# A change to a kernel

A Trainium2 kernel in raw Bass. Each change is traced through the code before it is run; then its result is given, and at the end why.

## The inputs

From the reference program:

~~~python
D_MODEL = 1024
BATCH = 1
SEQ = 256
DEPTH = 2
HEAD_DIM = 64
RET_DIM = D_MODEL // 4
RET_HEADS = RET_DIM // HEAD_DIM
RET_CHUNK = 128
SSD_DIM = D_MODEL // 2
SSD_HEADS = SSD_DIM // HEAD_DIM
SSD_GROUPS = 2
SSD_STATE = 64
SSD_CONV = 4
SSD_CHUNK = 128
SSD_CONV_DIM = SSD_DIM + 2 * SSD_GROUPS * SSD_STATE
SWA_DIM = D_MODEL // 4
SWA_HEADS = SWA_DIM // HEAD_DIM
SWA_KV_HEADS = 2
SWA_KV_DIM = SWA_KV_HEADS * HEAD_DIM
WINDOW = 128
REL_BUCKETS = 32
REL_MAX_DIST = WINDOW
MIX_DIM = RET_DIM + SSD_DIM + SWA_DIM
IN_SIZES = (RET_DIM, RET_DIM, RET_DIM, RET_DIM,
            SSD_DIM, SSD_CONV_DIM, SSD_HEADS,
            SWA_DIM, SWA_KV_DIM, SWA_KV_DIM)
IN_DIM = sum(IN_SIZES)
D_FF = 2816
N_EXPERTS = 8
TOP_K = 2
D_FF_EXPERT = 3584
N_DENSE = (DEPTH + 1) // 2
N_MOE = DEPTH // 2
DEEPNORM_ALPHA = (2 * DEPTH) ** 0.25
DEEPNORM_BETA = (8 * DEPTH) ** -0.25
LN_EPS = 1e-5
CHUNK = 64
N_MEM = 256
MLSTM_HEADS = 4
MLSTM_WIDTH = D_MODEL
QKV_BLOCK = 4
MLSTM_CONV = 4
def setup_inputs(seed=0):
    out = dict(first_inputs(seed))
    for name, value in second_inputs(seed + 1).items():
        if name != "x":
            out[name + "_2"] = value
    return out
def setup_inputs(seed=0):
    import zlib
    import numpy as np
    out = dict(_drawn_inputs(seed))
    spreads = {}
    factors = {'conv_b': 3.517,
     'ssd_norm_w': 2.783,
     'sinks': 7.304,
     'router_b': 4.965,
     'ml_conv_b_2': 3.308,
     'ml_norm_g_2': 6.043,
     'ml_skip_2': 8.0,
     'cv_ln_g_2': 4.883,
     'cv_ln_b_2': 5.718,
     'cv_b_pw_2': 3.518,
     'norm_x_2': 8.0,
     'norm_mem_2': 8.0,
     'norm_ffn_2': 2.706,
     'ffn_b_up_2': 2.691,
     'ffn_dw_b_2': 2.776,
     'final_norm_2': 2.786}
    for name, (base, spread) in spreads.items():
        noise = np.random.default_rng([zlib.crc32(name.encode()), seed]).standard_normal(out[name].shape)
        drawn = base * np.exp(spread * noise) if base else spread * noise
        out[name] = __import__('jax').numpy.asarray(drawn.astype(out[name].dtype))
    for name, factor in factors.items():
        out[name] = (out[name] * factor).astype(out[name].dtype)
    return out
~~~

## The kernel

This version passes the check below. Parts that the changes do not touch are left out, as marked.

~~~python
import math
import numpy as np
import concourse.bass as bass
from concourse import mybir
from contextlib import ExitStack
F32 = mybir.dt.float32
F32R = mybir.dt.float32r
I32 = mybir.dt.int32
ACT = mybir.ActivationFunctionType
ALU = mybir.AluOpType
AX = mybir.AxisListType.X
AP = bass.AP
D = 1024
S = 256
# ... lines 15 to 41 left out
    half = 32
# ... lines 43 to 78 left out
def u_blk(w, n0, n1, key, kc=4):
# ... lines 80 to 149 left out
    def up(self, *step):
        self.n += self.unit
        self.total = max(self.total, self.n)
        if step:
            assert self.at.setdefault(step, self.n) == self.n, step
        return self.sem, self.unit
# ... lines 156 to 172 left out
def emit_program(nc, ctx, A, out):
# ... lines 174 to 182 left out
    X1H, X1L = sb("X1H", [128, 8, 256], F32R), sb("X1L", [128, 8, 256], F32R)
    X2H, X2L = sb("X2H", [128, 8, 256], F32R), sb("X2L", [128, 8, 256], F32R)
    X = sb("X", [128, 2, D])
# ... lines 186 to 192 left out
    PS = ctx.enter_context(nc.psum_tensor("PS", [128, 8, 512], F32))
# ... lines 194 to 227 left out
    HSC, HSH = sm(8), sm(8)
# ... lines 229 to 237 left out
    hi, lo, used = sig("hi"), sig("lo"), sig("used")
    pe_fm, act_fm, dve_fm, act_ev, pe_tm = sig("pe_fm"), sig("act_fm"), sig("dve_fm"), sig("act_ev"), sig("pe_tm")
    pe_front, act_front, dve_front = sig("pe_front"), sig("act_front"), sig("dve_front")
    pe_ada, dve_ada = sig("pe_ada"), sig("dve_ada")
    pe_mix, act_mix, dve_mix, pool_mix = sig("pe_mix"), sig("act_mix"), sig("dve_mix"), sig("pool_mix")
    pe_res, act_res, dve_res = sig("pe_res"), sig("act_res"), sig("dve_res")
# ... lines 244 to 256 left out
    for names, r, src in rows:
# ... lines 258 to 281 left out
    def modc(l, part, c):
        return MOD[:, l, 8 * part + c:8 * part + c + 1]
    mem_cols, early_cols = nc.dram_tensor("scr_mem", [128, 2048], F32), nc.dram_tensor("scr_keys", [5, 128, 512], F32)
    plan = stream_plan(A, mem_cols[:].rearrange("p (c n) -> p c n", c=8))
    CH = {}
# ... lines 287 to 291 left out
    nth = {i: n for n, i in enumerate(halved)}
    moe_first, moe_last = CH["moe0g"][0], CH["moe7d"][-1]
    ring, slot_of, before, held = [0, 1], [], [], {}
    EARLY = {CH["in0dt"][0]: NRAW + 3, CH["in0x"][2]: NRAW + 4, CH["in0q"][0]: NRAW + 5}
# ... lines 296 to 317 left out
    def hi_of(i):
        return HI[:, nth[i] % NH, 0:size(i)].rearrange("p (c n) -> p c n", c=plan[i][1].shape[1])
    def lo_of(i):
        return LO[:, nth[i] % NH, 0:size(i)].rearrange("p (c n) -> p c n", c=plan[i][1].shape[1])
    cursor = {"hi": 0, "lo": 0}
    def load(s, i):
        if before[i] is not None:
            s.wait_ge(*(used if before[i] in whole else lo)(last_use.get(before[i], before[i])))
        elif slot_of[i] in (2, 3):
            s.wait_ge(*dve_ada("step", ADA1 - 1))
            s.wait_ge(*pe_ada("sum", 2))
        elif slot_of[i] == NRAW + 4:
# ... lines 330 to 337 left out
    def split_hi(a):
        n = cursor["hi"]
        cursor["hi"] += 1
        if n < len(halved):
            i = halved[n]
            a.wait_ge(*raw[slot_of[i]](i))
            if n >= NH:
                a.wait_ge(*used(halved[n - NH]))
            a.activation(HI[:, n % NH, 0:size(i)], raw_at(i), ACT.Copy).then_inc(*hi.up(i))
    def split_lo(v):
        m = cursor["lo"]
        cursor["lo"] += 1
        if m < len(halved):
# ... lines 351 to 353 left out
            v.tensor_tensor(LO[:, m % NH, 0:n], raw_at(i), HI[:, m % NH, 0:n].bitcast(F32), ALU.subtract).then_inc(
                *lo.up(i))
    def mm3(t, o, lh, ll, rh, rl, first, last):
        t.matmul(o, lh, rh, start=first, stop=False)
        t.matmul(o, lh, rl, start=False, stop=False)
        return t.matmul(o, ll, rh, start=False, stop=last)
    def mm_fm(t, i, bank, H, L, nb, kcs):
        w = plan[i][1].shape[2]
        m = min(w, 128)
        c, o = slice(m * nb, m * nb + m), PS[0:m, bank, 256 * nb:256 * nb + 256]
# ... lines 364 to 369 stand in the diff
            ts, ns = slice(128 * tt, 128 * tt + 128), slice(512 * nb, 512 * nb + 512)
            return mm3(t, PS[:, banks[2 * tt + nb], :], LH(c)[:, ts], LL(c)[:, ts], h[:, c, ns], l[:, c, ns],
                       first and c == 0, last and c == 1)
        if last:
            for q in range(4):
                piece(0, q // 2, q % 2)
# ... lines 376 to 383 left out
    def mm_down_pair(t, pair, LH, LL, banks, finished):
        for q in range(4):
            ts, ns = slice(128 * (q // 2), 128 * (q // 2) + 128), slice(512 * (q % 2), 512 * (q % 2) + 512)
            for n, i in enumerate(pair):
                for c in range(2):
                    z = mm3(t, PS[:, banks[q], :], LH(n, c)[:, ts], LL(n, c)[:, ts], hi_of(i)[:, c, ns], lo_of(i)[:, c, ns],
                            False, n + c == 2)
                if n == 0 and q == 3:
                    z.then_inc(*used.up(i))
# ... lines 393 to 395 left out
    def bank_done(key, q):
        return pe_tm(key, q) if q < 3 else used(CH[key][-1])
    def pe_gemm_fm(t, key, H, L, banks, ready):
        for j, i in enumerate(CH[key]):
            b, nbs = banks[j % len(banks)], max(1, plan[i][1].shape[2] // 128)
            t.wait_ge(*lo(i))
            if j >= len(banks):
                t.wait_ge(*act_ev(key, j - len(banks)))
# ... lines 404 to 412 stand in the diff
            z.then_inc(*used.up(i))
    def pe_gemm_tm(t, key, H, L, banks, ready, between=None):
        for j, i in enumerate(CH[key]):
            if between:
                between(j)
                if j == 3:
                    break
            t.wait_ge(*lo(i))
            t.wait_ge(*ready(j))
            if between and j == 2:
                t.wait_ge(*lo(CH[key][3]))
                t.wait_ge(*ready(3))
                mm_down_pair(t, CH[key][2:], lambda n, c: H[:, 4 + 2 * n + c, :], lambda n, c: L[:, 4 + 2 * n + c, :], banks,
                             key).then_inc(*used.up(CH[key][3]))
            else:
                mm_down(t, i, lambda c: H[:, 2 * j + c, :], lambda c: L[:, 2 * j + c, :], banks, j == 0, j == 3,
                        key).then_inc(*used.up(i))
    def pe_gemm_blk(t, key, j, H, L, banks, ready):
        i = CH[key][j]
        t.wait_ge(*lo(i))
        t.wait_ge(*ready(2 * j + 1))
        for c in range(4):
            for tt in range(2):
                ts, kc = slice(128 * tt, 128 * tt + 128), 4 * j + c
                z = mm3(t, PS[:, banks[tt], :], H[:, kc, ts], L[:, kc, ts], hi_of(i)[:, c, :], lo_of(i)[:, c, :],
                        kc == 0, kc == 7)
        z.then_inc(*used.up(i))
    def turn(t, parts):
        for d, s_ in parts:
            n = s_.shape[0]
            z = t.transpose(d, s_, ident[0:n, 0:n])
        return z
    XF = ar(0, 8, 256)
    def pe_to_fm(t, tag, src, banks, half=None, order=(0, 1, 2, 3), ready=None):
        for n, cp in enumerate(order):
            b = banks[cp % len(banks)]
            if n >= len(banks):
                t.wait_ge(*dve_fm(tag, "lo", order[n - len(banks)]))
            if half and cp % 2 == 0:
                t.wait_ge(*half(cp // 2))
            if ready:
                t.wait_ge(*ready(cp))
# ... lines 455 to 460 stand in the diff
        for cp in order:
            a.wait_ge(*pe_fm(tag, cp))
            for ci in range(2):
                c = 2 * cp + ci
                z = a.activation(H[:, c, :], fm_bank(banks, cp, ci), ACT.Copy, scale=1.0 if scale(c) is None else scale(c))
            z.then_inc(*act_fm.up(tag, cp))
    def dve_fm_scaled(v, tag, banks, H, L, scale, order=(0, 1, 2, 3)):
        for cp in order:
            v.wait_ge(*act_fm(tag, cp))
            for ci in range(2):
                c = 2 * cp + ci
                h = H[:, c, :].bitcast(F32)
                if scale(c) is None:
                    z = v.tensor_tensor(L[:, c, :], fm_bank(banks, cp, ci), h, ALU.subtract)
                else:
                    z = v.scalar_tensor_tensor(L[:, c, :], fm_bank(banks, cp, ci), scale(c), h, ALU.mult, ALU.subtract)
            z.then_inc(*dve_fm.up(tag, "lo", cp))
    def act_fm_biased(a, tag, banks, func, scale, bias, cols=XF):
        for cp in range(4):
            a.wait_ge(*pe_fm(tag, cp))
            for ci in range(2):
                c = 2 * cp + ci
                z = a.activation(cols[:, c, :], fm_bank(banks, cp, ci), func, bias=bias(c), scale=scale(c))
            z.then_inc(*act_fm.up(tag, cp))
    def dve_fm_biased(v, tag, H, L, cols=XF):
        for cp in range(4):
            cs = slice(2 * cp, 2 * cp + 2)
            v.wait_ge(*act_fm(tag, cp))
            v.tensor_copy(H[:, cs, :], cols[:, cs, :]).then_inc(*dve_fm.up())
            v.wait_ge(*dve_fm.last())
            v.tensor_tensor(L[:, cs, :], cols[:, cs, :], H[:, cs, :].bitcast(F32), ALU.subtract).then_inc(
                *dve_fm.up(tag, "lo", cp))
    def act_to_fm(a, tag, H, cols):
        for cp in range(4):
            a.wait_ge(*dve_fm(tag, "xf", cp))
            a.activation(H[:, 2 * cp:2 * cp + 2, :], cols[:, 2 * cp:2 * cp + 2, :], ACT.Copy).then_inc(*act_fm.up(tag, cp))
    def dve_lo_fm(v, tag, H, L, cp, cols):
        v.wait_ge(*act_fm(tag, cp))
        v.tensor_tensor(L[:, 2 * cp:2 * cp + 2, :], cols[:, 2 * cp:2 * cp + 2, :],
                        H[:, 2 * cp:2 * cp + 2, :].bitcast(F32), ALU.subtract).then_inc(*dve_fm.up(tag, "lo", cp))
    def pool_rsqrt(g, dst, src, eps, *step):
        g.tensor_scalar(dst, src, eps, None, ALU.add).then_inc(*pool_rs.up())
        g.wait_ge(*pool_rs.last())
        g.tensor_tensor(dst, dst, view(MHALF, [0, dst.shape[1]]), ALU.pow).then_inc(*pool_rs.up(*step))
    def act_softplus(a, sa, sv, tmps, *step, between=None):
        x, tt, u, w, z = tmps
        a.wait_ge(*sv(*step, "signed"))
        a.activation(tt, x, ACT.Abs).then_inc(*sa.up())
        a.wait_ge(*sa.last())
        a.activation(tt, tt, ACT.Exp, scale=-1.0).then_inc(*sa.up(*step, "exp"))
# ... lines 511 to 514 left out
    def dve_softplus(v, sa, sv, dst, src, sign, tmps, *step, between=(None, None)):
        x, tt, u, w, z = tmps
        v.tensor_scalar(x, src, sign, None, ALU.mult).then_inc(*sv.up(*step, "signed"))
# ... lines 518 to 520 left out
        v.tensor_scalar(u, tt, 1.0, None, ALU.add).then_inc(*sv.up(*step, "plus1"))
# ... lines 522 to 532 left out
        v.tensor_tensor(w, w, tt, ALU.mult).then_inc(*sv.up())
        v.wait_ge(*sv.last())
        v.tensor_tensor(w, w, u, ALU.mult).then_inc(*sv.up())
        v.tensor_tensor(z, z, tt, ALU.mult).then_inc(*sv.up())
# ... lines 537 to 543 left out
    SUMMED = (ar(2304, 2048), RAW[:, 3, :], RAW[:, 3, 0:1024], ar(12288, 2048), ar(14336, 2048), ar(12288, 2048),
# ... lines 545 to 569 left out
    def ada_load(s, m):
# ... lines 571 to 575 left out
        elif m == ADA1:
            s.wait_ge(*dve_res("z", 0, 0, 1))
# ... lines 578 to 581 left out
    def ada_step(v, m):
        n, parts, sl, slot, _, before_ = ADA[m]
        v.wait_ge(*ada_in[sl](m))
        for i, (k, c0, cols) in enumerate(parts):
            o, src = SUMMED[n][:, c0:c0 + cols], slot[:, cols * i:cols * i + cols]
# ... lines 587 to 595 left out
    def pe_ada_first(t, bank):
        acc = SUMMED[0]
        t.wait_ge(*dve_ada("step", ADA_OF[0]))
        for q in range(4):
# ... lines 600 to 602 left out
            turn(t, [(PS[:, b, 128 * j:128 * j + 128], acc[:, 512 * q + 128 * j:512 * q + 128 * j + 128])
                     for j in range(4)]).then_inc(*pe_ada.up("turn", 0, q))
    def dve_ada_first(v, bank):
        for q in range(4):
            v.wait_ge(*pe_ada("turn", 0, q))
# ... lines 608 to 613 left out
    def pe_ada_sum(t, n, bank, at=0):
# ... lines 615 to 619 left out
    def dve_ada_sum(v, n, bank, at=0):
# ... lines 621 to 633 left out
    def sp_rows(s):
        for k in range(2):
            s.dma_start(X[:, k, :], A["x"][0, 128 * k:128 * k + 128, :]).then_inc(*xin.up())
    def sp_tables(s):
        s.dma_start(CST[:, C_ONE:C_HOT], A["cst"][:, C_ONE:C_HOT]).then_inc(*cst.up())
    def pe_front_program(t):
        t.wait_ge(*cst0.all())
        t.wait_ge(*par0.all())
        turn(t, [(PS[:, 0, 0:128], PR[:, 0, :])]).then_inc(*pe_front.up("param", 0))
# ... lines 643 to 648 left out
        turn(t, [(PS[:, 1, 0:late_at - 128], PR[0:late_at - 128, 1, :])]).then_inc(*pe_front.up("param", 1))
# ... lines 650 to 662 left out
    def act_front_program(a):
        for tile, dst, src in row_dmas:
            if tile == 0:
                a.dma_start(dst, src).then_inc(*par0.up())
        a.dma_start(POSI, A["positions"]).then_inc(*small.up())
        o = 0
        for src, n in ((A["dt_bias"], 16), (A["a_log"], 16), (A["d_skip"], 16), (A["sinks"], 8), (A["router_b"], 8),
                       (A["ml_b_gate_2"], 16)):
            a.dma_start(SROW[:, o:o + n], AP(src.tensor, src.offset, [[n, 1], [1, n]])).then_inc(*small.up())
            o += n
        for tile, dst, src in row_dmas:
            if tile:
                a.dma_start(dst, src).then_inc(*par.up())
# ... lines 676 to 740 left out
    def act_late_params(a, n):
        if n == 0:
            a.wait_ge(*dve_fm(("f", 0), "lo", 3))
            a.dma_start(WR[:, :, :], A["router_w"][0].rearrange("(c p) n -> p c n", p=128)).then_inc(*misc.up())
        for dst, src in late_dmas[n::7]:
            a.dma_start(dst, src).then_inc(*par_late.up())
    def pe_late_params(t, g):
# ... lines 748 to 751 left out
        turn(t, [(PS[:, 2 + g % 2, 128 * (i - 4 * g):128 * (i - 4 * g) + r], PR2(i)[0:r, :])
# ... lines 753 to 759 left out
    def pe_rows(t, tag, cols, bank=0):
        for h in range(2):
            turn(t, [(PS[:, bank + h, 128 * c:128 * c + 128], view(cols[:, 4 * h + c:4 * h + c + 1], [0, 128]))
                     for c in range(4)]).then_inc(*pe_res.up("rows", tag, h))
    def act_rows(a, tag, dst, bank=0):
        for h in range(2):
            a.wait_ge(*pe_res("rows", tag, h))
            a.activation(dst[:, 512 * h:512 * h + 512], PS[:, bank + h, :], ACT.Copy).then_inc(*act_res.up("rows", tag, h))
# ... lines 768 to 770 left out
    def sp_gains(s, l, j):
        for q, nm in enumerate(("ln_g", "ln_b")):
# ... lines 773 to 776 left out
    def dve_residual(v, l, j, key, between):
        v.wait_ge(*act_res("rows", (l, j), 1))
        for k in range(2):
            for nb in range(2):
                ns, q = slice(512 * nb, 512 * nb + 512), 2 * k + nb
                v.wait_ge(*bank_done(key, q))
                v.tensor_tensor(TT[:, k, ns], PS[:, 4 + q, :], GB[:, ns], ALU.mult).then_inc(*dve_res.up())
                v.wait_ge(*dve_res.last())
                v.scalar_tensor_tensor(X[:, k, ns], X[:, k, ns], ALPHA, TT[:, k, ns], ALU.mult, ALU.add).then_inc(
                    *dve_res.up())
                v.wait_ge(*dve_res.last())
                v.bn_stats(STT[:, k, 6 * nb:6 * nb + 6], X[:, k, ns]).then_inc(*dve_res.up())
            v.wait_ge(*dve_res.last())
            v.bn_aggr(MV[:, k, :], STT[:, k, 0:12]).then_inc(*dve_res.up("var", l, j, k))
        between()
        for k in range(2):
            v.wait_ge(*pool_rs("res", l, j, k))
# ... lines 794 to 800 stand in the diff
        v.tensor_tensor(X[:, k, :], X[:, k, :], LNR[:, 0, :], ALU.mult).then_inc(*dve_res.up())
        v.wait_ge(*dve_res.last())
        v.tensor_tensor(X[:, k, :], X[:, k, :], LNR[:, 1, :], ALU.add).then_inc(*dve_res.up("x", l, j, k))
    def dve_combine(v, l, j):
        nl, sc, sh = ((0, 32, 24), (1, 8, 0), (1, 32, 24))[2 * l + j]
        v.tensor_tensor(HSC, pcols(f"ln_g{l}{j}", 8), MOD[:, nl, sc:sc + 8], ALU.mult)
        v.tensor_tensor(HSH, pcols(f"ln_b{l}{j}", 8), MOD[:, nl, sc:sc + 8], ALU.mult).then_inc(*dve_res.up())
        v.wait_ge(*dve_res.last())
        v.tensor_tensor(HSH, HSH, MOD[:, nl, sh:sh + 8], ALU.add).then_inc(*dve_res.up("combined", l, j))
# ... lines 810 to 818 left out
    FV, FDT = ar(15650, 256), ar(15906, 256)
# ... lines 820 to 825 left out
    DTt, AA, T8, U8, CS, CSN = [SMT[:, 16 + 16 * i:32 + 16 * i] for i in range(6)]
    m4 = SMT[:, 112:116]
    mx, ng, den, ek = [SMT[:, 128 + 8 * i:136 + 8 * i] for i in range(4)]
    def halves(a):
        return a.rearrange("p (t h) -> p t h", t=2)
    def pe_mixer1(t, l):
# ... lines 832 to 838 stand in the diff
            if c > 1:
                t.wait_ge(*act_mix("xs", l, c - 2))
            turn(t, [(PS[:, 4 + c % 2, 128 * tt:128 * tt + 128], XC1[:, c, 128 * tt:128 * tt + 128])
                     for tt in range(2)]).then_inc(*pe_mix.up("xs", l, c))
        def turn_qk(cp):
            t.wait_ge(*dve_mix("lg", l, 2 * cp))
            turn(t, [(PS[:, 6 + cp, 256 * ci + 128 * tt:256 * ci + 128 * tt + 128],
                      R[:, tt, 128 * (2 * cp + ci):128 * (2 * cp + ci) + 128])
                     for ci in range(2) for tt in range(2)]).then_inc(*pe_mix.up("qt", l, cp))
        def ret_scores(h):
            b, pr, ch = 6 + h % 2, slice(64 * (h % 2), 64 * (h % 2) + 64), h // 2
# ... lines 850 to 853 left out
        def logits(h):
            b, base, kv = LGB[h], 64 * (h % 2), h // 2
            kc, pr = 2 if base == 64 * kv else 3, slice(base, base + 64)
# ... lines 857 to 862 left out
            t.matmul(PS[:, b, 0:128], QK[pr, h // 2, 0:128], QK[pr, kc, 0:128], start=True, stop=True)
            t.matmul(PS[:, b, 128:384], QK[pr, h // 2, 128:256], QK[pr, kc, :], start=True, stop=True).then_inc(
# ... lines 865 to 872 left out
        def turn_probs(h):
# ... lines 874 to 879 left out
                t.wait_ge(*act_mix("pt", l, h - 2))
            turn(t, [(PS[:, b, 128 * i:128 * i + 128], LG[:, h, 128 * i:128 * i + 128]) for i in range(3)]).then_inc(
                *pe_mix.up("pt", l, h))
        def cb(g):
            pr = slice(64 * g, 64 * g + 64)
            t.wait_ge(*dve_mix("e8", l, 6 + g))
# ... lines 886 to 902 stand in the diff
        t.matmul(PS[:, 3, 0:8], tri, AA[:, 0:8], start=True, stop=True)
        t.matmul(PS[:, 3, 8:16], ones, AA[:, 0:8], start=True, stop=False)
        t.matmul(PS[:, 3, 8:16], tri, AA[:, 8:16], start=False, stop=True).then_inc(*pe_mix.up("cs", l))
        pe_gemm_fm(t, f"in{l}k", X1H, X1L, [7], ready)
        pe_gemm_fm(t, f"in{l}v", X1H, X1L, [2], ready)
        t.wait_ge(*act_ev(f"in{l}k", 0))
        t.matmul(PS[:, 7, 0:256], swap, QK[:, 2, :], start=True, stop=True).then_inc(*pe_mix.up("ks", l))
        t.wait_ge(*act_mix("xc", l, 1))
        t.wait_ge(*act_ev(f"in{l}x", 2))
# ... lines 912 to 914 left out
        t.wait_ge(*act_ev(f"in{l}v", 0))
        turn(t, [(PS[:, 2, 128 * k:128 * k + 128], FV[:, 128 * k:128 * k + 128]) for k in range(2)]).then_inc(
# ... lines 917 to 926 left out
        t.wait_ge(*act_ev(f"in{l}r0", 1))
# ... lines 928 to 938 left out
        t.wait_ge(*act_ev(f"in{l}r1", 1))
# ... lines 940 to 968 left out
        def turn_mix(cp):
            t.wait_ge(*dve_mix(("swa", "retout", "ssd", "ssd")[cp], l))
            turn(t, [(PS[:, MIX_BANKS[cp], 256 * ci + 128 * tt:256 * ci + 128 * tt + 128],
                      R[:, tt, 128 * (2 * cp + ci):128 * (2 * cp + ci) + 128])
                     for ci in range(2) for tt in range(2)]).then_inc(*pe_fm.up(("mix", l), cp))
# ... lines 974 to 981 left out
        def out_rows(n):
            i = CH[f"out{l}"][n]
            t.wait_ge(*lo(i))
            t.wait_ge(*dve_fm(("mix", l), "lo", n))
            mm_down(t, i, lambda c: X2H[:, 2 * n + c, :], lambda c: X2L[:, 2 * n + c, :], [4, 5, 6, 7], n == 0,
                    False).then_inc(*used.up(i))
        t.wait_ge(*act_ev(f"in{l}r2", 1))
# ... lines 989 to 1001 left out
        if l == 1:
            t.wait_ge(*dve_fm(("mix", 1), "lo", 1))
            t.wait_ge(*dve_res("combined", 1, 0))
            pe_rows(t, "scale", HSC, 2)
        out_rows(1)
        if l == 1:
            t.wait_ge(*dve_fm(("mix", 1), "lo", 3))
            pe_rows(t, "shift", HSH)
# ... lines 1010 to 1013 left out
            pe_ada_sum(t, 2, 2)
        pair = CH[f"out{l}"][2:]
        for n in range(2):
            t.wait_ge(*lo(pair[n]))
            t.wait_ge(*dve_fm(("mix", l), "lo", 2 + n))
# ... lines 1019 to 1024 stand in the diff
        def rows(j, dst, fn):
            a.wait_ge(*used(CH[f"in{l}r{j}"][1]))
            for k in range(2):
                a.activation(dst[:, k, :], PS[:, k, :], fn).then_inc(*act_ev.up(f"in{l}r{j}", k))
        def ev_x(j):
            a.wait_ge(*used(CH[f"in{l}x"][j]))
            a.activation(XP[:, 2 * j:2 * j + 2, 3:259], PS[:, 4 + j % 2, :].rearrange("p (c n) -> p c n", c=2),
                         ACT.Copy).then_inc(*act_ev.up(f"in{l}x", j))
# ... lines 1033 to 1044 left out
            a.activation(PT1[:, h, :], PS[:, 2 + h % 2, 0:384], ACT.Copy).then_inc(*act_mix.up("pt", l, h))
        def decay(g):
            a.wait_ge(*dve_mix("e8", l, 4 * g + 3))
            a.activation(E8[:, 4 * g:4 * g + 4, :], E8[:, 4 * g:4 * g + 4, :], ACT.Exp).then_inc(*act_mix.up("e8", l, g))
        def first_x():
            a.wait_ge(*pool_mix("pad", l))
# ... lines 1051 to 1066 stand in the diff
        a.wait_ge(*pe_mix("dt", l))
        a.activation(AVD[:, :, 128:136], PS[:, 3, 0:16].rearrange("p (k n) -> p k n", k=2),
                     ACT.Copy).then_inc(*act_mix.up("dt", l))
        act_softplus(a, act_mix, dve_mix, (T8, U8, CS, CSN, AA), "dt", l, between=first_x)
        if l == 0:
            act_bias_in(a)
# ... lines 1073 to 1076 left out
        a.wait_ge(*used(CH[f"in{l}q"][0]))
        a.activation(QK[:, 0:2, :], PS[:, 6, :].rearrange("p (c n) -> p c n", c=2), ACT.Copy).then_inc(
            *act_ev.up(f"in{l}q", 0))
        split_hi(a)
        silu_x(1)
        a.wait_ge(*used(CH[f"in{l}k"][0]))
        a.activation(QK[:, 2, :], PS[:, 7, 0:256], ACT.Copy).then_inc(*act_ev.up(f"in{l}k", 0))
        split_hi(a)
        silu_x(2)
        a.wait_ge(*used(CH[f"in{l}v"][0]))
        a.activation(FV, PS[:, 2, 0:256], ACT.Copy).then_inc(*act_ev.up(f"in{l}v", 0))
# ... lines 1088 to 1100 left out
        for cp in range(2):
# ... lines 1102 to 1149 left out
    def dve_mixer1(v, l):
# ... lines 1151 to 1156 left out
        def conv(j):
            v.wait_ge(*act_ev(f"in{l}x", j))
# ... lines 1159 to 1195 left out
        def rotate():
# ... lines 1197 to 1199 left out
            v.wait_ge(*act_ev(f"in{l}r0", 1))
# ... lines 1201 to 1310 left out
        def gated(k):
            v.wait_ge(*pe_mix("y", l, k))
            v.tensor_tensor(XS[:, k, :], PS[:, 4 + k, :], XS[:, k, :], ALU.add).then_inc(*dve_mix.up())
            v.wait_ge(*act_ev(f"in{l}r2", k))
# ... lines 1315 to 1359 left out
    def pe_ffn(t, key, tag, free_g, free_u, done, before_end, paired=False):
        n = 0
        for p in range(N_PAIRS + 1):
            if p < N_PAIRS:
                for half, nm in ((0, "g"), (1, "u")):
                    i, b = CH[key + nm][p], (p % 2) * 2 + half
                    t.wait_ge(*lo(i))
                    if p > 1:
                        t.wait_ge(*(free_u(p - 2) if half else free_g(p - 2)))
# ... lines 1369 to 1378 stand in the diff
                before_end()
                pair = CH[key + "d"][N_PAIRS - 2:]
                for q, i in zip(downs(p), pair):
                    t.wait_ge(*lo(i))
                    t.wait_ge(*dve_ffn(key, "lo", q))
                mm_down_pair(t, pair, lambda n, c: RH3[:, (N_PAIRS - 2 + n) % 3, c, :],
                             lambda n, c: RL3[:, (N_PAIRS - 2 + n) % 3, c, :], [4, 5, 6, 7], key + "d").then_inc(
                    *used.up(pair[1]))
            for q in downs(p) if p < N_PAIRS or not paired else ():
                i = CH[key + "d"][q]
                t.wait_ge(*lo(i))
                t.wait_ge(*dve_ffn(key, "lo", q))
                if q == N_PAIRS - 1:
                    before_end()
                mm_down(t, i, lambda c: RH3[:, q % 3, c, :], lambda c: RL3[:, q % 3, c, :], [4, 5, 6, 7], q == 0,
                        q == N_PAIRS - 1, key + "d").then_inc(*used.up(i))
                done(n, p)
                n += 1
    def act_hidden(a, key, p, src):
        a.wait_ge(*dve_ffn(key, "hid", p))
        if p > 2:
            a.wait_ge(*used(CH[key + "d"][p - 3]))
        a.activation(RH3[:, p % 3].rearrange("p c n -> p (c n)"), src, ACT.Copy).then_inc(*act_ffn.up(key, "hi", p))
    def dve_hidden(v, key, p, src):
        v.wait_ge(*act_ffn(key, "hi", p))
        v.tensor_tensor(RL3[:, p % 3].rearrange("p c n -> p (c n)"), src,
                        RH3[:, p % 3].rearrange("p c n -> p (c n)").bitcast(F32), ALU.subtract).then_inc(
            *dve_ffn.up(key, "lo", p))
    MEM, MSQ, MT = ar(8192, 2, 1024), ar(10240, 2, 1024), ar(13602, 8, 256)
    MEM_BANKS = (0, 1, 3, 2)
# ... lines 1409 to 1412 left out
    def act_memory_squares(a):
        act_squares(a, MEM, lambda k, ns: MSQ[:, k, ns], lambda q: mem_in(1), "mem")
    def dve_memory(v):
        v.wait_ge(*pool_rs("rms", "mem"))
        dve_scale(v, MEM, MEM, RSM, "mem")
    def pe_memory(t):
        t.wait_ge(*dve_two("normed", 1, "mem"))
        t.wait_ge(*act_res("rows", (0, 1), 1))
        for cp in range(4):
            if cp > 1:
                t.wait_ge(*act_front("late", (1, 2)[cp - 2]))
            turn(t, [(PS[:, MEM_BANKS[cp], 256 * ci + 128 * tt:256 * ci + 128 * tt + 128],
                      MEM[:, tt, 128 * (2 * cp + ci):128 * (2 * cp + ci) + 128])
                     for ci in range(2) for tt in range(2)]).then_inc(*pe_fm.up("mem", cp))
    def act_memory(a):
        for cp in range(4):
            a.wait_ge(*pe_fm("mem", cp))
            a.activation(MT[:, 2 * cp:2 * cp + 2, :], PS[:, MEM_BANKS[cp], :].rearrange("p (c n) -> p c n", c=2),
                         ACT.Copy).then_inc(*act_fm.up("mem", cp))
        a.wait_ge(*act_fm("mem", 3))
        a.dma_start(mem_cols[:], MT.rearrange("p c n -> p (c n)")).then_inc(*mem_out.up())
    def sp_memory_cols(s, tag, free):
        s.wait_ge(*free)
# ... lines 1436 to 1443 left out
    def pe_keys(t, i, cols, bank):
        t.wait_ge(*raw[slot_of[i]](i))
        w = raw_cols(i)
        for nb in range(2):
            for c in range(8):
                z = t.matmul(PS[:, bank, 256 * nb:256 * nb + 256], w[:, c, 128 * nb:128 * nb + 128], cols[:, c, :],
                             start=(c == 0), stop=(c == 7))
        z.then_inc(*used.up(i))
    EARLY_ROOM = [ar(o, 512) for o in (16128, 11528, 12040, 11528, 12040)]
    def act_early(a, n, bank):
        a.wait_ge(*used(CH["ek"][n]))
        if n == 3:
            a.wait_ge(*keys_out(2))
        a.activation(EARLY_ROOM[n], PS[:, bank, :], ACT.Copy).then_inc(*act_ev.up("ek", n))
    def act_early_out(a, n):
        a.wait_ge(*act_ev("ek", n))
# ... lines 1460 to 1469 left out
    def pe_ffn1(t):
# ... lines 1471 to 1473 left out
                pe_ada_sum(t, 2 + n // 9, 2 * ((p + 1) % 2))
            if n == 28:
                pe_ada_sum(t, 6, 2 * ((p + 1) % 2), 16)
        def before_end():
            t.wait_ge(*dve_ada("mod", 6))
            t.wait_ge(*dve_ffn("ffn", "hid", N_PAIRS - 1))
# ... lines 1480 to 1491 stand in the diff
            if p < N_PAIRS - 1:
                split_hi(a)
            a.wait_ge(*used(CH["ffng"][p]))
            if p > 1:
                a.wait_ge(*dve_ffn("ffn", "hid", p - 2))
# ... lines 1497 to 1510 left out
    def dve_ffn1(v):
# ... lines 1512 to 1517 left out
        def hidden(p):
            v.wait_ge(*act_ffn("ffn", "silu", p))
            v.wait_ge(*used(CH["ffnu"][p]))
# ... lines 1521 to 1523 left out
        dve_fm_biased(v, ("f", 0), X1H, X1L)
# ... lines 1525 to 1556 left out
    GL = X1L[:, :, :].rearrange("p a b -> p (a b)").rearrange("p (s c n) -> p s c n", s=2, c=8)
    RHm = X2H[:, :, :].rearrange("p a b -> p (a b)").rearrange("p (s c n) -> p s c n", s=4, c=4)
    RLm = X2L[:, :, :].rearrange("p a b -> p (a b)").rearrange("p (s c n) -> p s c n", s=4, c=4)
    def pe_router(t):
# ... lines 1561 to 1563 left out
        t.wait_ge(*act_ev("ek", 0))
        for cp in range(4):
            if cp % 2 == 0:
                t.wait_ge(*dve_res("z", 1, 0, cp // 2))
            turn(t, [(PS[:, cp, 256 * ci + 128 * tt:256 * ci + 128 * tt + 128],
                      X[:, tt, 128 * (2 * cp + ci):128 * (2 * cp + ci) + 128])
                     for ci in range(2) for tt in range(2)]).then_inc(*pe_moe.up("xf", cp))
# ... lines 1571 to 1583 left out
    def act_router(a):
        a.wait_ge(*dve_res("combined", 1, 0))
        for cp in range(4):
# ... lines 1587 to 1594 left out
    def dve_router(v):
        v.wait_ge(*act_res("rows", "shift", 1))
        v.wait_ge(*dve_res("z", 1, 0, 1))
# ... lines 1598 to 1604 left out
        for cp in (1, 3):
# ... lines 1606 to 1645 left out
    def dve_select(v, x):
        s_ = x % 2
        if x > 1:
            v.wait_ge(*pe_moe("turn", x - 2))
# ... lines 1650 to 1669 left out
    def act_gather(a, x, half):
        a.wait_ge(*pe_moe("gather", x, half))
        if x > 1:
            a.wait_ge(*used(CH[f"moe{x - 2}u"][13]))
# ... lines 1674 to 1680 left out
    def pe_turn(t, x):
        if x:
            t.wait_ge(*dve_moe("gather", x, 1))
        turn(t, [(PS[:, 7 if x else 6, 128 * k:128 * k + 128], PG[:, x % 2, k, :]) for k in range(2)]).then_inc(*pe_moe.up("turn", x))
    def act_turn(a, x):
        a.wait_ge(*pe_moe("turn", x))
        if x > 1:
            a.wait_ge(*pe_moe("scatter", x - 2, 3))
        a.activation(PGT[:, x % 2, :], PS[:, 7 if x else 6, 0:256], ACT.Copy).then_inc(*act_moe.up("turn", x))
    def scatter_bank(x, q):
        return q if x == 7 else 7
    def pe_scatter(t, x, q):
# ... lines 1693 to 1695 left out
        if x < 7:
            t.wait_ge(*(dve_moe("scatter", x, q - 1) if q else act_moe("turn", x + 1)))
        t.matmul(PS[:, scatter_bank(x, q), :], PGT[:, x % 2, 128 * k:128 * k + 128], YE[:, x % 2, ns], start=True,
                 stop=True).then_inc(*pe_moe.up("scatter", x, q))
    def dve_scatter(v, x, q):
        k, ns = q // 2, slice(512 * (q % 2), 512 * (q % 2) + 512)
        v.wait_ge(*pe_moe("scatter", x, q))
        v.tensor_tensor(X[:, k, ns], X[:, k, ns], PS[:, scatter_bank(x, q), :], ALU.add).then_inc(
# ... lines 1704 to 1729 left out
    def pe_moe_program(t):
# ... lines 1731 to 1734 left out
        for n in range(7 * NEXP + 1):
            x, b = n // 7, n % 7
            for q, nm in ((0, "g"), (1, "u")) if x < NEXP else ():
                bk = 2 * q + n % 2
                for k in range(2):
                    i = CH[f"moe{x}{nm}"][2 * b + k]
                    t.wait_ge(*lo(i))
# ... lines 1742 to 1745 left out
                    for c in range(4):
                        kc = 4 * k + c
                        z = mm3(t, PS[:, bk, :], GH[:, x % 2, kc, :], GL[:, x % 2, kc, :], hi_of(i)[:, c, :],
                                lo_of(i)[:, c, :], kc == 0, kc == 7)
                    z.then_inc(*used.up(i))
# ... lines 1751 to 1755 left out
    def pe_down(t, n):
        x, b = n // 7, n % 7
        for half in range(2):
            i = CH[f"moe{x}d"][2 * b + half]
            t.wait_ge(*lo(i))
# ... lines 1761 to 1770 left out
            z.then_inc(*used.up(i))
            if n == 54 and half == 0:
                pe_turn_hidden(t, 55)
    def pe_turn_hidden(t, n):
# ... lines 1775 to 1777 left out
        turn(t, [(PS[:, 4, 128 * j:128 * j + 128], HFm[:, n % 2, 128 * j:128 * j + 128]) for j in range(4)]).then_inc(
            *pe_moe.up("hid", n))
    def act_hidden_moe(a, n):
        a.wait_ge(*pe_moe("hid", n))
        if n > 2:
            a.wait_ge(*used(CH[f"moe{(n - 3) // 7}d"][2 * ((n - 3) % 7) + 1]))
# ... lines 1784 to 1789 left out
    def act_moe_program(a):
# ... lines 1791 to 1797 left out
        for n in range(7 * NEXP + 1):
# ... lines 1799 to 1803 left out
            if x < NEXP:
                split_hi(a)
                a.wait_ge(*used(CH[f"moe{x}g"][2 * b + 1]))
# ... lines 1807 to 1819 left out
    def dve_moe_program(v):
        dve_router(v)
        dve_select(v, 0)
        for k in range(2):
            v.wait_ge(*dve_res("x", 1, 0, k))
            v.tensor_scalar(X[:, k, :], X[:, k, :], ALPHA, None, ALU.mult).then_inc(*dve_moe.up("x", k))
# ... lines 1826 to 1828 left out
        for n in range(7 * NEXP + 1):
# ... lines 1830 to 1834 left out
            if x < NEXP:
# ... lines 1836 to 1841 left out
                v.wait_ge(*used(CH[f"moe{x}u"][2 * b + 1]))
# ... lines 1843 to 1855 left out
    def dve_y(v, x):
        if x > 1:
            v.wait_ge(*pe_moe("scatter", x - 2, 3))
        for nb in range(2):
            ns = slice(512 * nb, 512 * nb + 512)
            v.wait_ge(*(pe_moe("lastdown") if (x, nb) == (7, 0) else used(CH[f"moe{x}d"][13])))
# ... lines 1862 to 1870 left out
    def dve_last_norm(v):
        for k in range(2):
# ... lines 1873 to 1876 left out
            z.then_inc(*dve_res.up())
            v.wait_ge(*dve_res.last())
            v.bn_aggr(MV[:, k, :], STT[:, k, 0:12]).then_inc(*dve_res.up("var", 1, 1, k))
            v.wait_ge(*dve_res("var", 1, 1, k))
# ... lines 1881 to 1884 left out
            z.then_inc(*dve_res.up("centred", k))
            v.wait_ge(*pool_rs("res", 1, 1, k))
            v.wait_ge(*dve_res("centred", k))
            for nb in range(2):
                ns = slice(512 * nb, 512 * nb + 512)
                v.scalar_tensor_tensor(X[:, k, ns], X[:, k, ns], RS[:, k:k + 1], LB2[:, ns], ALU.mult,
                                       ALU.add).then_inc(*dve_res.up("x", 1, 1, 2 * k + nb))
# ... lines 1892 to 2011 left out
    VF = ar(15624, 4, 256)
    QF, KF = ar(4336, 8, 256), ar(12552, 8, 256)
# ... lines 2014 to 2050 left out
        for nb in range(2):
# ... lines 2052 to 2067 left out
    def pe_layer2(t, l):
        ready = lambda tag: lambda q: dve_fm((tag, l), "lo", q)
        places = fm_places(l)
        def chunk(key, j, H, L, first=None, middle=None):
# ... lines 2072 to 2103 left out
        def gates(j, part, first, last):
            for k in range(2):
                for n, c in enumerate(part):
                    src = (QF, KF, VF)[j]
# ... lines 2108 to 2122 left out
        for cp in range(2):
# ... lines 2124 to 2130 left out
        for cp in range(2, 4):
# ... lines 2132 to 2137 left out
        for cp in range(2):
            product(0, cp, XC, 0, act_two("qkv", 2, cp + 2, l))
        chunk(f"in2{l}a", 3, X1H, X1L)
        for cp in range(2, 4):
# ... lines 2142 to 2144 left out
        for cp in range(4):
# ... lines 2146 to 2223 left out
        for cp in range(4):
# ... lines 2225 to 2359 left out
        for cp in range(4):
# ... lines 2361 to 2409 left out
        for cp in range(4):
# ... lines 2411 to 2606 left out
        for cp in range(4):
# ... lines 2608 to 2948 left out
~~~

## The check

Each version is built for the chip and then run in the instruction-level simulator with its race detector on. The run must end, and the outputs must be finite and agree with the reference within bounds. A version can fail by a data race, a semaphore race, a deadlock, NaN or inf, wrong values, a read of memory that it has not written, or a refusal by the build. The simulator fills memory that was never written with NaN and refuses most reads of bytes that still belong to an earlier tile.

## Change 1, to the kernel above

~~~diff
--- before.py
+++ after.py
@@ -364,6 +364,12 @@
         for kc in kcs:
             z = mm3(t, o, hi_of(i)[:, kc, c], lo_of(i)[:, kc, c], H[:, kc, :], L[:, kc, :], kc == 0, kc == 7)
         return z
+    def mm_fm_both(t, i, bank, H, L, kcs):
+        for kc in kcs:
+            for nb in range(2):
+                c, o = slice(128 * nb, 128 * nb + 128), PS[:, bank, 256 * nb:256 * nb + 256]
+                z = mm3(t, o, hi_of(i)[:, kc, c], lo_of(i)[:, kc, c], H[:, kc, :], L[:, kc, :], kc + nb == 0, kc + nb == 8)
+        return z
     def mm_down(t, i, LH, LL, banks, first, last, finished=None):
         h, l = hi_of(i), lo_of(i)
         def piece(c, tt, nb):
@@ -404,9 +410,8 @@
             if j == 0:
                 for q in range(4):
                     t.wait_ge(*ready(q))
-                    z = mm_fm(t, i, b, H, L, 0, (2 * q, 2 * q + 1))
-                for nb in range(1, nbs):
-                    z = mm_fm(t, i, b, H, L, nb, range(8))
+                    z = (mm_fm_both(t, i, b, H, L, (2 * q, 2 * q + 1)) if nbs == 2 else
+                         mm_fm(t, i, b, H, L, 0, (2 * q, 2 * q + 1)))
             else:
                 for nb in range(nbs):
                     z = mm_fm(t, i, b, H, L, nb, range(8))
@@ -455,6 +460,19 @@
             turn(t, [(PS[:, b, 256 * ci + 128 * tt:256 * ci + 128 * tt + 128],
                       src[:, tt, 128 * (2 * cp + ci):128 * (2 * cp + ci) + 128])
                      for ci in range(2) for tt in range(2)]).then_inc(*pe_fm.up(tag, cp))
+    def pe_rows_to_fm(t, tag, src, half, free=None):
+        for tt in range(2):
+            for cp in range(4):
+                if tt == 0:
+                    t.wait_ge(*half(0, cp // 2))
+                    if free:
+                        t.wait_ge(*free(cp))
+                elif cp % 2 == 0:
+                    t.wait_ge(*half(1, cp // 2))
+                z = turn(t, [(PS[:, cp, 256 * ci + 128 * tt:256 * ci + 128 * tt + 128],
+                              src[:, tt, 128 * (2 * cp + ci):128 * (2 * cp + ci) + 128]) for ci in range(2)])
+                if tt:
+                    z.then_inc(*pe_fm.up(tag, cp))
     def fm_bank(banks, cp, ci):
         return PS[:, banks[cp % len(banks)], 256 * ci:256 * ci + 256]
     def act_fm_scaled(a, tag, banks, H, scale, order=(0, 1, 2, 3)):
@@ -794,7 +812,7 @@
             for nb in range(2):
                 xs = X[:, k, 512 * nb:512 * nb + 512]
                 z = v.tensor_scalar(xs, xs, MV[:, k, 0:1], RS[:, k:k + 1], ALU.subtract, ALU.mult)
-                z.then_inc(*(dve_res.up("z", l, j, nb) if k else dve_res.up()))
+                z.then_inc(*(dve_res.up("z", l, j, nb) if k else dve_res.up("z0", l, j, nb)))
     def dve_gains(v, l, j, k):
         v.wait_ge(*dve_res("z", l, j, 1))
         v.wait_ge(*gains(l, j, 1))
@@ -832,7 +850,11 @@
         if l == 0:
             t.wait_ge(*xin.all())
             t.wait_ge(*act_front("bias", 3))
-        pe_to_fm(t, ("h", l), X, [4, 5], (lambda nb: dve_res("z", 0, 1, nb)) if l else None)
+        if l == 0:
+            pe_to_fm(t, ("h", 0), X, FIRST_BANKS)
+        else:
+            pe_rows_to_fm(t, ("h", 1), X, lambda tt, nb: dve_res("z" if tt else "z0", 0, 1, nb),
+                          lambda cp: act_fm("mem", MEM_BANKS.index(cp)))
         ready = lambda q: dve_fm(("h", l), "lo", q)
         rows = lambda j, k: pe_gemm_blk(t, f"in{l}r{j}", k, X1H, X1L, [0, 1], ready)
         def turn_x(c):
@@ -886,17 +908,32 @@
             t.matmul(PS[:, 4 + g, 0:256], XC1[pr, 4, 0:128], XC1[pr, 5, :], start=True, stop=True)
             t.matmul(PS[:, 4 + g, 256:384], XC1[pr, 4, 128:256], XC1[pr, 5, 128:256], start=True, stop=True).then_inc(
                 *pe_mix.up("cb", l, g))
-        pe_gemm_fm(t, f"in{l}dt", X1H, X1L, [3], ready)
-        for j, i in enumerate(CH[f"in{l}x"]):
+        chunks = CH[f"in{l}x"]
+        if l == 0:
+            pe_gemm_fm(t, "in0dt", X1H, X1L, [3], ready)
+        else:
+            dt = CH["in1dt"][0]
+            t.wait_ge(*lo(dt))
+            t.wait_ge(*lo(chunks[0]))
+            for q in range(4):
+                t.wait_ge(*ready(q))
+                z = mm_fm(t, dt, 6, X1H, X1L, 0, (2 * q, 2 * q + 1))
+                if q == 3:
+                    z.then_inc(*used.up(dt))
+                z = mm_fm_both(t, chunks[0], 4, X1H, X1L, (2 * q, 2 * q + 1))
+            z.then_inc(*used.up(chunks[0]))
+        for j, i in enumerate(chunks):
             t.wait_ge(*lo(i))
             if j == 2:
                 t.wait_ge(*act_ev(f"in{l}x", 0))
-            mm_fm(t, i, 4 + j % 2, X1H, X1L, 0, range(8))
-            if j == 0:
+            if l == 0 or j:
+                mm_fm(t, i, 4 + j % 2, X1H, X1L, 0, range(8))
+            if j == l:
                 t.wait_ge(*act_ev(f"in{l}dt", 0))
                 turn(t, [(PS[:, 3, 8 * k:8 * k + 8], FDT[0:8, 128 * k:128 * k + 128]) for k in range(2)]).then_inc(
                     *pe_mix.up("dt", l))
-            mm_fm(t, i, 4 + j % 2, X1H, X1L, 1, range(8)).then_inc(*used.up(i))
+            if l == 0 or j:
+                mm_fm(t, i, 4 + j % 2, X1H, X1L, 1, range(8)).then_inc(*used.up(i))
         pe_gemm_fm(t, f"in{l}q", X1H, X1L, [6], ready)
         t.wait_ge(*dve_mix("a", l))
         t.wait_ge(*cst.all())
@@ -1019,6 +1056,7 @@
         mm_down_pair(t, pair, lambda n, c: X2H[:, 4 + 2 * n + c, :], lambda n, c: X2L[:, 4 + 2 * n + c, :], [4, 5, 6, 7],
                      f"out{l}").then_inc(*used.up(pair[1]))
     SQR = ar(10770, 2, 512)
+    FIRST_BANKS = [4, 5]
     MIX_BANKS = (2, 3, 0, 1)
     LGB = (6, 3, 7, 2)
     def act_mixer1(a, l):
@@ -1051,16 +1089,16 @@
             ev_x(0)
         if l == 0:
             a.wait_ge(*dve_ada("mod", 0))
-            act_fm_biased(a, ("h", 0), [4, 5], ACT.Identity, lambda c: modc(0, 1, c), lambda c: modc(0, 0, c))
+            act_fm_biased(a, ("h", 0), FIRST_BANKS, ACT.Identity, lambda c: modc(0, 1, c), lambda c: modc(0, 0, c))
         else:
             a.wait_ge(*dve_res("combined", 0, 1))
-            act_fm_biased(a, ("h", 1), [4, 5], ACT.Identity, lambda c: HSC[:, c:c + 1], lambda c: HSH[:, c:c + 1])
+            act_fm_biased(a, ("h", 1), [0, 1, 2, 3], ACT.Identity, lambda c: HSC[:, c:c + 1], lambda c: HSH[:, c:c + 1])
         if l == 1:
             split_hi(a)
         else:
             act_bias_out(a)
         a.wait_ge(*used(CH[f"in{l}dt"][0]))
-        a.activation(FDT[0:8, :], PS[0:8, 3, 0:256], ACT.Copy).then_inc(*act_ev.up(f"in{l}dt", 0))
+        a.activation(FDT[0:8, :], PS[0:8, 6 if l else 3, 0:256], ACT.Copy).then_inc(*act_ev.up(f"in{l}dt", 0))
         if l == 0:
             split_hi(a)
         split_hi(a)
@@ -1369,10 +1407,11 @@
                     if p + half == 0:
                         for q in range(4):
                             t.wait_ge(*dve_fm(tag, "lo", q))
-                            mm_fm(t, i, b, X1H, X1L, 0, (2 * q, 2 * q + 1))
+                            z = mm_fm_both(t, i, b, X1H, X1L, (2 * q, 2 * q + 1))
                     else:
                         mm_fm(t, i, b, X1H, X1L, 0, range(8))
-                    mm_fm(t, i, b, X1H, X1L, 1, range(8)).then_inc(*used.up(i))
+                        z = mm_fm(t, i, b, X1H, X1L, 1, range(8))
+                    z.then_inc(*used.up(i))
                     done(n, p)
                     n += 1
             if p == N_PAIRS and paired:
@@ -1480,12 +1519,12 @@
             pe_late_params(t, 0)
             pe_late_params(t, 1)
             pe_rows(t, (0, 1), MOD[:, 0, 40:48])
-        pe_to_fm(t, ("f", 0), X, [2, 3], lambda nb: dve_res("z", 0, 0, nb))
+        pe_rows_to_fm(t, ("f", 0), X, lambda tt, nb: dve_res("z" if tt else "z0", 0, 0, nb))
         pe_ffn(t, "ffn", ("f", 0), lambda p: act_ffn("ffn", "silu", p) if p not in (2, 5) else dve_ada("mod", 3 + p // 3),
                lambda p: dve_ffn("ffn", "hid", p), done, before_end, True)
     def act_ffn1(a):
         a.wait_ge(*dve_res("combined", 0, 0))
-        act_fm_biased(a, ("f", 0), [2, 3], ACT.Identity, lambda c: HSC[:, c:c + 1], lambda c: HSH[:, c:c + 1])
+        act_fm_biased(a, ("f", 0), [0, 1, 2, 3], ACT.Identity, lambda c: HSC[:, c:c + 1], lambda c: HSH[:, c:c + 1])
         split_hi(a)
         for p in range(N_PAIRS):
             split_hi(a)
~~~

### Trace

**Step 1. Hunks in order.**
- New `mm_fm_both`: both 256-column halves of one bank, interleaved by kc, with one start flag.
- `pe_gemm_fm`, j == 0: uses it when `nbs == 2`; ready(q) is unchanged.
- New `pe_rows_to_fm`: transposes the rows of tt=0, then tt=1, into banks 0–3; `pe_fm` rises at tt=1.
- `dve_residual`: the k=0 increments get the name "z0".
- `pe_mixer1` head: l=0 keeps banks 4, 5 as `FIRST_BANKS`; l=1 uses the new transposes, with `act_fm("mem", ...)` as the free wait.
- `pe_mixer1` body: at l=1 the dt chunk (bank 6) is interleaved with x0 (bank 4), and the dt turn moves into j == 1.
- `FIRST_BANKS` is defined; `act_mixer1` reads banks 0–3 for h1 and bank 6 for FDT.
- `pe_ffn`: the first chunk goes through `mm_fm_both`.
- `pe_ffn1`/`act_ffn1`: f0 moves from banks 2, 3 to banks 0–3.

**Step 2. Flags in `mm_fm_both`.** `kc + nb == 0` holds only at kc=0, nb=0. `kc + nb == 8` holds only at kc=7, nb=1. Does the nb=1 half lose its start? By the Trainium skill's PSUM page, first_mm clears the written bits over the whole 2 KiB bank on the quadrants written, here all 128 partitions. Thus kc=0, nb=1 finds clear bits at columns 256–511 and overwrites. Its second and third matmuls add.
At kc=1 both halves add. No second start clears the open nb=0 group, whereas a start for each half would have. The nb=0 half never gets a stop of its own, the bank's last matmul (kc=7, nb=1) does; on hardware the same page measures no effect of last_mm. With calls (0,1), (2,3), (4,5), (6,7), the start falls only in the first call. The arithmetic is right.

**Step 3. Widths.** The slices are 128·nb..+128, so w must be 256. `pe_gemm_fm` guards with `nbs == 2`; a width of 128 or less takes `mm_fm`, as k, v and dt do. In `pe_ffn` the displaced code ran nb 0 and 1 with m = 128, so w is 256 there too. x0 had the same two halves. z is bound before `used.up(i)` on both branches.

**Step 4. "z0" as a signal.** `up("z0", l, j, nb)` advances n by one unit, as the bare `up()` did, so later values do not move. Does z0 cover what is read? At tt=0, cp=0 reads X[:,0,0:256] and cp=1 reads 256:512, both within nb=0 (`cp // 2` = 0). cp=2 and 3 read 512:1024 with nb=1.
At tt=1 the wait falls at cp 0 and 2, each half before its first read. DVE is then writing X[:,1], other bytes. The later in-place gains on X[:,0] are in functions whose call sites are omitted. However, `pe_fm(tag, 3)` still comes after every transpose, so a gains call behind `dve_fm_biased` stays ordered.

**Step 5. f0 in banks 0–3.** Who held banks 0 and 1? `MIX_BANKS` gives cp 2 and 3 to banks 0 and 1. PE waits `dve_fm(("mix", l), "lo", 2 + n)` for both before the out pair, and DVE's "lo" follows ACT's read. cp 0 and 1 (banks 2, 3) are waited in `out_rows`. Gate rows from `pe_rows` are read by ACT before `act_res("rows", (l, j), 1)`, which opens `dve_residual`; z0 therefore comes after that read.
A DVE read of an ada sum in bank 2 would matter if it lay between z0 and the old z. The printed loop has no such read, and `between()` runs before it.

**Step 6. f0 back into the FFN.** The first g matmul writes bank 0 after `dve_fm(tag, "lo", 0)`, and that follows ACT's read of bank 0. The q=1..3 pieces stay in bank 0. Bank 1 (u0), then 2 and 3 (p=1), come after all four lo waits. While ACT reads bank cp, PE may transpose into bank cp+1, a different bank. The ACT list [0, 1, 2, 3] with cp % 4 matches.

**Step 7. h1 in banks 0–3.** MEM_BANKS is (0, 1, 3, 2), so index(2) = 3 and index(3) = 2. Bank 2 waits act_fm mem 3, bank 3 waits mem 2, and these are the ACT readers of those very banks. z0 of (0,1) orders the gate rows. The call placing `act_memory` before `act_mixer1(1)` is left out; `pe_memory` depends on FFN-end rows, so the printed code shows no opposite order. Bank 3 is next written by the dt turn, which waits `act_ev("in1dt", 0)`, issued after ACT finished all h1 reads. Rows in banks 0 and 1, and v in bank 2, come after the ready waits.

**Step 8. Banks 4 and 6 at l=1.** Both held FFN down sums, read by DVE as `PS[:, 4 + q, :]` before the "var" step, hence before any z0. x0 starts in bank 4 after ready(0). FDT reads `PS[0:8, 6 ...]` after used(dt), while PE works in bank 4 or 5. The q chunk writes bank 6 later; PE has passed `act_ev(dt)` in the j == 1 trip, so that read is finished. dt writes 8 partitions of bank 6 with its own start at kc=0.

**Step 9. Loop trips at l=1.** j=0: only the lo wait, no matmul, no second `used.up`. j=1: bank 5 half 0, wait act_ev dt, turn, half 1, used(x1). j=2: waits act_ev x0, then bank 4. used rises dt, x0, x1, x2, each once. At l=0, `j == l` is j=0 and the old order is intact.

**Step 10. Can the added lo waits deadlock?** PE now needs lo(x0) before used(dt), and lo(x1) before pe_mix("dt"). ACT runs one `split_hi` at l=1 before waiting used(dt) and one after. A cycle needs x0's split to be the one after.
`split_hi` waits `used(halved[n - NH])`. In `act_ffn1` three splits precede the wait on the first ffng chunk, by which time every out chunk was already split. So those three indices are at least f, f+1, f+2; NH is likely at least 3. Three slots suffice for dt, x0 and x1 together once the FFN is consumed. A split placed right after used(dt) fits the index that dt's slot frees, d + NH, which would leave x0 and x1 already done. The exact cursor and the DVE `split_lo` order are in omitted lines.

**Step 11. Correction of scope for step 10.** DVE had to give lo(x0) without pe_mix("dt") in the old order too; for lo(x1) no printed line shows this. It remains the open point, without a printed cycle.

**Step 12. Names and legality.** `FIRST_BANKS` is bound in `emit_program` before the programs run. The PE operands are SBUF tensors and every output lies within one bank.

**Step 13. Weighing.** No printed line yields a fault. The riskiest new access is the single-start accumulation, closed by the bank-wide clear; the transposes into banks 0–3 are closed by z0 and the mem waits. The residual doubt is the split order behind lo(x0) and lo(x1), which would show as a deadlock. The forecast is a pass.

Verdict before the run: it passes the check (chance of passing: 82 in 100).

### Result

The version passed the check. It also gave the right result on a Trainium2 chip.

## Why change 1 passed

A near version failed with a data race:

~~~text
PsumBankConflict: PSUM bank conflict (core 0): PE WRITE(PS) and the earlier DVE READ(PS) both use PSUM bank 6, partitions 0-31, and nothing orders them: the earlier instruction is DVE instruction #15 and engine PE is only synchronized with DVE instructions through #14.
Prior Instruction I-3093 : DVE TensorReduce wait:S[pe_ada]>=3 out=[dt.float32@MOD_set+8:[[96, 128], [1, 4]]] in=[dt.float32@PS_set+3072:[[4096, 128], [128, 4], [1, 128]]] op=AluOpType.add axis=AxisListType.X  update:S[dve_ada]++1
[cut]
~~~

From that version to this one:

~~~diff
--- before.py
+++ after.py
@@ -852,5 +852,5 @@
             t.wait_ge(*act_front("bias", 3))
         if l == 0:
-            pe_to_fm(t, ("h", 0), X, [4, 5, 6, 7])
+            pe_to_fm(t, ("h", 0), X, FIRST_BANKS)
         else:
             pe_rows_to_fm(t, ("h", 1), X, lambda tt, nb: dve_res("z" if tt else "z0", 0, 1, nb),
@@ -1057,4 +1057,5 @@
                      f"out{l}").then_inc(*used.up(pair[1]))
     SQR = ar(10770, 2, 512)
+    FIRST_BANKS = [4, 5]
     MIX_BANKS = (2, 3, 0, 1)
     LGB = (6, 3, 7, 2)
@@ -1089,5 +1090,5 @@
         if l == 0:
             a.wait_ge(*dve_ada("mod", 0))
-            act_fm_biased(a, ("h", 0), [4, 5, 6, 7], ACT.Identity, lambda c: modc(0, 1, c), lambda c: modc(0, 0, c))
+            act_fm_biased(a, ("h", 0), FIRST_BANKS, ACT.Identity, lambda c: modc(0, 1, c), lambda c: modc(0, 0, c))
         else:
             a.wait_ge(*dve_res("combined", 0, 1))
~~~

The place that breaks most easily is a new bank list for the transposes, because another engine may still be reading a bank the list gains. The near version used `[4, 5, 6, 7]` for h0. PE then wrote bank 6 while DVE #15, a TensorReduce into `MOD_set+8`, could still be reading it: PS offset 3072 / 512 = 6. PE was synchronized only through #14. The reduce waits for `pe_ada` to reach 3 and writes four columns of `MOD` from column 8, which fits q=2 of `dve_ada_first`, whose wait on `pe_ada("turn", 0, q)` is printed; the line of the reduce itself is left out.

In this version `FIRST_BANKS = [4, 5]` keeps h0 off bank 6, the same two banks as the passing kernel. No printed line says which banks the earlier reductions read; that h0 is safe in banks 4 and 5 rests on the passing kernel, which already used them there. PE's own later write to bank 6 for the q chunk follows `ready`, hence ACT's h0 read, which waits for `dve_ada("mod", 0)`.

At layer 1, banks 0–3 are covered by z0 and the `act_fm("mem", ...)` waits, and bank 6 by the residual read before z0. In `mm_fm_both` one start clears the whole bank's bits (PSUM page).

The deciding rule is the message's: two engines on one bank and quadrant need an order. The PSUM page also calls such a pair a collision.

The trace in hindsight. The forecast was right. Steps 5, 7 and 8 close the new bank uses, and step 2 the single start. Step 1 records that l=0 "keeps banks 4, 5"; the trace did not ask what widening that list would meet, which is the near version's fault. Step 10 leaned on the unseen chunk order ("every out chunk was already split") and on a lower bound for NH, and step 7 on the unseen place of `act_memory`. The pass settles the doubt of step 11 over lo(x1), and the possible ada read of bank 2 in step 5, for this schedule.

To carry over. When a transpose gets more or other PSUM banks, find for each added bank the last reader on another engine and the wait that orders PE after it; for a start shared by two halves of a bank, check that only the first matmul clears the bits.
